# A change to a kernel

A Trainium2 kernel in raw Bass. Each change is traced through the code before it is run; then its result is given, and at the end why.

## The inputs

From the reference program:

~~~python
D_MODEL = 1024
BATCH = 1
SEQ = 1024
DEPTH = 1
N_META = 16
HGRN_HEAD_V = 128
HGRN_WIDTH = D_MODEL // 2
HGRN_HEADS = HGRN_WIDTH // HGRN_HEAD_V
HGRN_EXPAND = 128
HGRN_KDIM = HGRN_HEADS * HGRN_EXPAND
CHUNK = 64
POOL_WINDOWS = (2, 4, 8, 16)
POOL_GROUPS = len(POOL_WINDOWS)
POOL_WIDTH = D_MODEL // 2
POOL_GROUP_DIM = POOL_WIDTH // POOL_GROUPS
D_FF = 2816
CONV_WIDTH = 3
EPS = 1e-6
LOG_FLOOR = 1e-30
SPLITS = (HGRN_KDIM, HGRN_KDIM, HGRN_WIDTH, HGRN_WIDTH, POOL_WIDTH, D_MODEL, D_MODEL)
IN_COLS = sum(SPLITS)
ATT_HEADS = 8
ATT_KV_HEADS = 2
ATT_HEAD_DIM = 64
ATT_GROUP = ATT_HEADS // ATT_KV_HEADS
WINDOW = 128
BLOCK = 128
ML_HEADS = 4
ML_HEAD_DIM = 128
ML_CHUNK = 64
CONV_WIDTH_2 = 4
MEM_LEN = 256
X_HEADS = 4
X_HEAD_DIM = 128
N_GROUPS = 4
EXPERTS_PER_GROUP = 8
N_EXPERTS = N_GROUPS * EXPERTS_PER_GROUP
TOP_K = 2
D_EXPERT = 512
MOE_BLOCK = 128
ATT_Q = ATT_HEADS * ATT_HEAD_DIM
ATT_KV = ATT_KV_HEADS * ATT_HEAD_DIM
ML_W = ML_HEADS * ML_HEAD_DIM
def setup_inputs(seed=0):
    out = dict(first_inputs(seed))
    for name, value in second_inputs(seed + 1).items():
        if name != "x":
            out[name + "_2"] = value
    return out
def setup_inputs(seed=0):
    import zlib
    import numpy as np
    out = dict(_drawn_inputs(seed))
    spreads = {}
    factors = {'ffn_conv_b': 3.187,
     'conv_b_2': 7.349,
     'att_sinks_2': 3.051,
     'norm_att_out_2': 5.505,
     'norm_ml_out_2': 5.01,
     'norm_cross_2': 8.0,
     'norm_mem_2': 8.0,
     'norm_ffn_2': 4.099,
     'b_router_group_2': 5.819,
     'b_router_expert_2': 6.589,
     'norm_final_2': 2.815}
    for name, (base, spread) in spreads.items():
        noise = np.random.default_rng([zlib.crc32(name.encode()), seed]).standard_normal(out[name].shape)
        drawn = base * np.exp(spread * noise) if base else spread * noise
        out[name] = __import__('jax').numpy.asarray(drawn.astype(out[name].dtype))
    for name, factor in factors.items():
        out[name] = (out[name] * factor).astype(out[name].dtype)
    return out
~~~

## The kernel

This version passes the check below. Parts that the changes do not touch are left out, as marked.

~~~python
from contextlib import ExitStack
import concourse.bass as bass
from concourse import mybir
F32 = mybir.dt.float32
F32R = mybir.dt.float32r
I32 = mybir.dt.int32
U32 = mybir.dt.uint32
ALU = mybir.AluOpType
ACT = mybir.ActivationFunctionType
AX = mybir.AxisListType
ds = bass.ds
P = 128
D = 1024
KD = D // P
SEQ = 1024
# ... lines 16 to 20 left out
TAPS = 3
LIVE = SEQ + TAPS - 1
FIRST = WIDE - LIVE
DFF = 2816
KF = DFF // P
# ... lines 26 to 34 left out
LIVES = ((0, 342), (342, 342), (684, 342))
SEQS = ((0, 512), (512, 512))
# ... lines 37 to 48 left out
MAXB = 2 * SEQ // P + NE
PAIRS = 63
ROUTER = NG + NE
def sems(ctx, nc, stage, names):
    return [nc.alloc_semaphore(name=f"{stage}_{n}") for n in names.split()]
# ... lines 54 to 57 left out
def buffer(ctx, nc, name, shape, dt=F32, side="left"):
    return ctx.enter_context(nc.sbuf_tensor(name, shape, dt, side=side))
# ... lines 60 to 92 left out
        self.loaded0, self.loaded1, self.hi_made, self.lo_made = sems(ctx, nc, name, "w_in0 w_in1 w_hi w_lo")
        self.raw, self.hi, self.lo = raw, hi, lo
        self.used = used
# ... lines 96 to 98 left out
    def high(self, act, n, s, round_):
        loads = 16
        act.wait_ge((self.loaded0, self.loaded1)[s], loads * round_ + loads)
        act.wait_ge(self.used, free(n))
        act.copy(self.hi[:, s, :, :], self.raw[:, s, :, :]).then_inc(self.hi_made, 1)
    def low(self, pool, n, s):
        pool.wait_ge(self.hi_made, n + 1)
        pool.tensor_tensor(self.lo[:, s, :, :], self.raw[:, s, :, :], self.hi[:, s, :, :], ALU.subtract).then_inc(self.lo_made, 1)
# ... lines 107 to 125 left out
def stage_load(nc, ctx, A, K, bank, h0, u, h0_dram, v_d, raw, w_in, early):
    (meta_in, gain_in, rows_in, rows_zero, ident_zero, ident_made, eps_made, made, turned, squared, rstd_made, scaled, x_turned, xn_turned, low_kept,
     high_kept, u_hi, u_lo, stored, first_hi, wv_hi, wv_lo, vmm, v_kept, v_out0, v_out1, zeros_made, zeros_out) = sems(
# ... lines 129 to 135 left out
    uh, ul = u
# ... lines 137 to 386 left out
def stage_hgrn_in(nc, ctx, A, K, bank, u, q_d, k_d, lf_d, raw, wh, wl, w_in, early):
    hi_made, lo_made, mm, taken, lb_made, chain, small, fixed, logged, q_out0, q_out1, kf_made, kf_out0, kf_out1 = sems(
# ... lines 389 to 442 left out
            def high(n):
                act.wait_ge(w_in[n % 2], 16 * (n // 2) + 16)
                if n >= 4:
                    act.wait_ge(mm, n - 1)
                act.copy(wh[:, n % 2, :, :], raw[:, n % 2, :, :]).then_inc(hi_made, 1)
# ... lines 448 to 479 left out
            def low(n):
                dve.wait_ge(hi_made, n - 1)
                dve.tensor_tensor(wl[:, n % 2, :, :], raw[:, n % 2, :, :], wh[:, n % 2, :, :], ALU.subtract).then_inc(lo_made, 1)
# ... lines 483 to 530 left out
    (w0, w1, hi_made, lo_made, dmm, kept, sig_out0, sig_out1, pool_chain, pooled, pool_out, pool_in, proj_in) = sems(
        ctx, nc, "g", "w0 w1 hi_made lo_made dmm kept sig_out0 sig_out1 pool_chain pooled pool_out pool_in proj_in")
# ... lines 533 to 680 left out
            def low(n):
                dve.wait_ge(hi_made, n + 1)
                dve.tensor_tensor(wl[:, n % 2, :, :], raw[:, n % 2, :, :], wh[:, n % 2, :, :], ALU.subtract).then_inc(lo_made, 1)
# ... lines 684 to 790 left out
            def high(n):
                act.wait_ge(w_in[n % 2], 16 * (n // 2))
                act.copy(wh[:, n % 2, :, :], raw[:, n % 2, :, :]).then_inc(hi_made, 1)
# ... lines 794 to 842 left out
     mm, b_made, a_made, z_made, z_hi, z_lo, out_in, out_hi_made, out_lo_made) = sems(
# ... lines 844 to 938 left out
            def high(n):
                act.wait_ge(w_in[n % 2], 16 * (n // 2) + 16)
                if n >= 2:
                    act.wait_ge(mm, NP * (n - 1))
                act.copy(wh[:, n % 2, :, :], raw[:, n % 2, :, :]).then_inc(hi_made, 1)
# ... lines 944 to 993 left out
            def low(n):
                dve.wait_ge(hi_made, n + 1)
                dve.tensor_tensor(wl[:, n % 2, :, :], raw[:, n % 2, :, :], wh[:, n % 2, :, :], ALU.subtract).then_inc(lo_made, 1)
# ... lines 997 to 1055 left out
def stage_project(nc, ctx, A, K, bank, name, weights, tiles_in, x, y, acc, splits, h, h_load, raw, w_in, out_raw, wh, wl, first_done, sq):
    mm, kept, squared, added, h_in0, h_in1 = sems(ctx, nc, name, "mm kept squared added h_in0 h_in1")
    h_in = (h_in0, h_in1)
# ... lines 1059 to 1061 left out
    with ExitStack() as inner:
# ... lines 1063 to 1107 left out
        def _(act):
            act.sem_inc(squared, 2)
            def square(n, s):
                act.wait_ge(kept, ready(n))
                act.wait_ge(added, free(n))
                act.activation(sq[:, s, :], y[:, ds(n, 1), 0:cols], ACT.Square).then_inc(squared, 1)
            act.sem_inc(wt.hi_made, 2)
# ... lines 1115 to 1123 left out
        def _(pool):
            pool.sem_inc(added, 2)
            pool.sem_inc(wt.lo_made, 4)
            for n in range(KD):
# ... lines 1128 to 1131 left out
                pool.wait_ge(squared, ready(n))
                if n == 0:
                    pool.tensor_copy(acc[:, :], sq[:, 0, :]).then_inc(added, 1)
# ... lines 1135 to 1153 stand in the diff
    cw, cb = VEC["conv_w"], VEC["conv_b"]
    gain = [vec[:, VEC["mix_post"] + k:VEC["mix_post"] + k + 1] for k in range(KD)]
    after = [vec[:, VEC["ffn_pre"] + k:VEC["ffn_pre"] + k + 1] for k in range(KD)]
    uh, ul = u
    NL = len(LIVES)
# ... lines 1159 to 1166 stand in the diff
    u2, c12, c22 = (t[:, 576 + j * BANK:576 + (j + 1) * BANK] for j in range(3))
    tw = temps[0]
    quads = lambda ap: ap.rearrange("p (k n) -> p k n", k=KH)
    rstd, token = g, acc
    with nc.Block() as block:
        def ring(b, q):
            return b[:, q % 4 // 2, q % 2 * KH:q % 2 * KH + KH, :]
# ... lines 1174 to 1180 stand in the diff
            if n in PLAIN:
                e, half = order(n)[i]
            elif i in (0, 4, 5):
                e, half = ((0, 0), (0, 1), (1, 1))[(0, 4, 5).index(i)]
            else:
                return quads(tw[:, {2: 0, 1: 1, 3: 2, 6: 3}[i], :]), None
            return raw[:, n % 2, e, half * KH:half * KH + KH, :], n
        def released(engine, q):
            n = tile_of(q)
            i = q - first_operand(n)
# ... lines 1191 to 1205 stand in the diff
            else:
# ... lines 1207 to 1213 stand in the diff
                if n >= 2:
                    raw_read(sp, n - 2)
                for e in range(2):
                    sp.dma_start(raw[:, n % 2, e, :, :], sources[e][:, :, n * P:(n + 1) * P]).then_inc(w_in[n % 2], 16)
            def store(n):
                sp.wait_ge(inner_made, n + 1)
# ... lines 1220 to 1222 left out
            for k in range(KD):
                sp.wait_ge(h_made, k + 1)
                sp.dma_start(h_store[:, k, :], h(k)).then_inc(stored, 16)
            load(3)
            store(0)
            for n in range(2, KF):
                if n + 2 < KF:
                    load(n + 2)
                if n == KF - 1:
                    raw_read(sp, n - 1)
                    sp.wait_ge(pmm, PRODUCTS * len(FAST) - 1)
# ... lines 1234 to 1236 left out
            raw_read(sp, KF - 1)
            down.load(sp, 2)
            down.load(sp, 3)
        @block.gpsimd
        def _(pool):
# ... lines 1242 to 1266 stand in the diff
            def three(out, q, k, xh, xl, first, last):
                pe.matmul(out, ring(wh, q)[:, k, :], xh, start=first, stop=False)
                pe.matmul(out, ring(wh, q)[:, k, :], xl, start=False, stop=False)
                return pe.matmul(out, ring(wl, q)[:, k, :], xh, start=False, stop=last)
            def slot(n, e, half):
                return first_operand(n) + order(n).index((e, half))
            def row_tile(n, k):
                for j, (c, w) in enumerate(LIVES):
                    cols = slice(c, c + w)
# ... lines 1276 to 1281 stand in the diff
                m.then_inc(u_used, 1)
# ... lines 1283 to 1289 stand in the diff
                for j, (c, w) in enumerate(HALVES):
                    cols = slice(c, c + w)
                    for k in range(KH):
                        m = three(bank[at[j]][:, 0:w], q, k, uh[row + k][:, cols], ul[row + k][:, cols], k == 0, k == KH - 1)
                m.then_inc(pmm, 1)
            def summed(q, at, j):
                for k in range(KH):
# ... lines 1297 to 1314 stand in the diff
                pe.wait_ge(lo_made, q + 3)
                if m:
                    pe.wait_ge(c22_made, m)
                summed(q + 2, B5, 0)
                pe.wait_ge(lo_made, q + 4)
# ... lines 1320 to 1326 stand in the diff
                pe.wait_ge(lo_made, q + 6)
                if m:
                    pe.wait_ge(c12_made, m)
                summed(q + 5, B3, 3)
                pe.wait_ge(lo_made, q + 7)
                pe.wait_ge(y_read, m + 1)
                for k in range(KH):
# ... lines 1334 to 1340 stand in the diff
                pe.wait_ge(sq_made, k + 1)
# ... lines 1342 to 1366 stand in the diff
            pe.wait_ge(lo_made, first_operand(KF - 1) + 2)
            pe.wait_ge(p1_kept, last)
            pe.wait_ge(c22_made, last)
            column_tile(KF - 1, 0, LIVES, GATE[KF - 1], 0).then_inc(gmm, 1)
            pe.wait_ge(lo_made, first_operand(KF - 1) + 4)
            pe.wait_ge(g_made, last)
            column_tile(KF - 1, 1, SEQS, UP[KF - 1], TAPS - 1).then_inc(down.tail_mm, 1)
        @block.scalar
        def _(act):
            def high(q):
                source, n = operand(q)
                if n is not None:
                    act.wait_ge(w_in[n % 2], 32 * (n // 2) + 32)
                else:
                    m = tile_of(q)
                    act.wait_ge(t_made, made_of(m, {2: 0, 1: 1, 3: 2, 6: 3}[q - first_operand(m)]))
                if q >= 4:
                    released(act, q - 4)
# ... lines 1385 to 1398 stand in the diff
                act.wait_ge(gmm, std(n) + 1)
                act.wait_ge(conv3, n)
                for j, (c, w) in enumerate(LIVES):
                    x = act.copy(g[:, c:c + w], bank[GATE[n][j]][:, 0:w])
                x.then_inc(g_std, 1)
            def gelu(n):
# ... lines 1405 to 1414 stand in the diff
                    x = act.copy(p1[:, c:c + w], bank[B1[j]][:, 0:w])
                x.then_inc(p1_kept, 1)
                high(q + 4)
                gelu(n - 1)
                for i in range(5, PRODUCTS + 4):
                    high(q + i)
            inverse_root(act, [bank[FIRST_SUMS[j]][:, 0:n] for j, (c, n) in enumerate(LIVES)], [rstd[:, c:c + n] for c, n in LIVES],
# ... lines 1422 to 1424 left out
            for k in range(KD):
                act.wait_ge(h_made, k + 1)
                act.wait_ge(sq_used, free(k))
                act.activation(part[:, k % 2, :], h(k), ACT.Square).then_inc(sq_made, 1)
                act.mul(uh[k], h(k), after[k]).then_inc(u_hi, 1)
            high(4)
            high(5)
            act.wait_ge(sq_used, ready(KD - 1))
# ... lines 1433 to 1457 stand in the diff
            gelu(KF - 2)
            keep_gate(KF - 1)
# ... lines 1460 to 1462 left out
            act.wait_ge(conv3, KF)
            act.activation(part[:, (KF - 1) % 2, 0:SEQ], part[:, (KF - 1) % 2, 0:SEQ], ACT.Gelu_apprx_tanh).then_inc(down.tail_gelu, 1)
        @block.vector
        def _(dve):
            taps = vec[:, cw:cw + TAPS * KF].rearrange("p (j k) -> p j k", j=TAPS)
            def scale(k):
                dve.scalar_tensor_tensor(y[:, k, :], y[:, k, :], gain[k], rstd[:, :], ALU.mult, ALU.mult).then_inc(scaled, 1)
            def add(k):
                dve.wait_ge(scaled, k + 1)
                dve.tensor_tensor(h(k), h(k), y[:, k, :], ALU.add).then_inc(h_made, 1)
            def low(k):
                dve.wait_ge(u_hi, k + 1)
                dve.scalar_tensor_tensor(ul[k], h(k), after[k], uh[k], ALU.mult, ALU.subtract).then_inc(u_lo, 1)
# ... lines 1476 to 1478 left out
            def stream(k):
                dve.wait_ge(stored, 16 * KD)
                dve.wait_ge(u_lo, k + 1)
                dve.wait_ge(sq_made, k + 1)
                dve.scalar_tensor_tensor(h(k), h(k), after[k], token[:, :], ALU.mult, ALU.mult).then_inc(v_made, 1)
            def stream_low(k):
                dve.wait_ge(v_hi, k + 1)
                dve.tensor_tensor(ul[k], h(k), uh[k], ALU.subtract).then_inc(v_lo, 1)
            def sums(kk):
                to = temps[kk % 2]
# ... lines 1489 to 1498 stand in the diff
                dve.tensor_tensor(to[:, 1, :], to[:, 0, :], a0, ALU.subtract).then_inc(s_made, 2)
                dve.wait_ge(s_made, KH * kk + 3)
                dve.tensor_tensor(to[:, 3, :], a1, to[:, 1, :], ALU.subtract).then_inc(s_made, 1)
            def sums_low(kk):
                for j in range(KH):
                    dve.wait_ge(s_hi, KH * kk + j + 1)
                    dve.tensor_tensor(sm[:, kk, 1, j, :], temps[kk % 2][:, j, :], sm[:, kk, 0, j, :], ALU.subtract).then_inc(s_lo, 1)
            def conv(n):
# ... lines 1507 to 1517 stand in the diff
                dve.wait_ge(conv2, n + 1)
# ... lines 1519 to 1534 stand in the diff
                    m = dve.tensor_tensor(half, half, by, ALU.mult)
                m.then_inc(inner_made, 1)
# ... lines 1537 to 1544 stand in the diff
                to, second = quads(tw[:, j, :]), quads(tw[:, (0, 0, 0, 1)[j], :])
                a, b = ((r(1, 0), r(0, 0)), (r(1, 1), second), (r(1, 1), r(1, 0)), (r(0, 1), second))[j]
                if j in (1, 3):
# ... lines 1548 to 1554 stand in the diff
                multiply(n - 1)
                if ahead:
                    combine(n + 1, 0)
                    combine(n + 1, 1)
                dve.wait_ge(pmm, PRODUCTS * m + 3)
                dve.wait_ge(y_read, m + 1)
                dve.wait_ge(inner_made, n)
                dve.tensor_tensor(c12, bank[B5][:, :], u2, ALU.add).then_inc(t3_made, 1)
                dve.wait_ge(pmm, PRODUCTS * m + 4)
                dve.tensor_tensor(u2, bank[B7][:, :], u2, ALU.add).then_inc(t3_made, 1)
                dve.wait_ge(t3_made, 2 * m + 2)
                dve.tensor_tensor(c22, bank[B5][:, :], u2, ALU.add).then_inc(c22_made, 1)
                if ahead:
                    combine(n + 1, 2)
                dve.wait_ge(pmm, PRODUCTS * m + 5)
                for j, (c, w) in enumerate(HALVES):
                    x = dve.tensor_tensor(g[:, c:c + w], bank[B2[j]][:, 0:w], p1[:, c:c + w], ALU.add)
                x.then_inc(g_made, 1)
                if ahead:
                    combine(n + 1, 3)
                dve.wait_ge(pmm, PRODUCTS * m + 6)
                dve.tensor_tensor(c12, bank[B3][:, :], c12, ALU.add).then_inc(c12_made, 1)
# ... lines 1577 to 1621 stand in the diff
            dve.wait_ge(lo_made, first_operand(KF - 1))
            down.sums(dve, 0)
            down.sums(dve, 1)
            conv(KF - 1)
# ... lines 1626 to 1628 left out
HALF_K = KF // 2
# ... lines 1630 to 1639 left out
KEPT_X = ("11",) * 4 + ("00",) * 3
STEPS = PRODUCTS * HALF_K
# ... lines 1642 to 1649 stand in the diff
        self.kept_w = [kept[:, j, :] for j in range(HALF_K)]
        self.kept_x = [kept[:, HALF_K + j, :] for j in range(HALF_K)]
# ... lines 1652 to 1655 left out
        self.first_q = first_operand(KF - 1) + 4
# ... lines 1657 to 1668 left out
    def transfers(self, step):
# ... lines 1670 to 1684 left out
        ahead = step - (5 * HALF_K + 5)
        if 0 <= ahead < HALF_K:
# ... lines 1687 to 1690 left out
    def by_dve(self, step):
        return step // HALF_K in LOW_BY_DVE
# ... lines 1693 to 1698 stand in the diff
            sp.wait_ge(self.x_lo, step - 3)
        if step < HALF_K:
            n = HALF_K + step
# ... lines 1702 to 1704 left out
    def weight_source(self, name, i, step, at):
        return self.kept_w[step % HALF_K] if name == KEPT_W[i] else self.piece(step, at)
    def row_source(self, name, i, step):
        return self.kept_x[step % HALF_K] if name == KEPT_X[i] else self.piece(step, 1)
# ... lines 1709 to 1718 left out
    def sums(self, dve, step):
        i = step // HALF_K
        dve.wait_ge(self.w_in[step % 4], self.landed(step))
        if self.is_sum(step, 0):
# ... lines 1723 to 1725 left out
            dve.tensor_tensor(self.t[step % 2], self.weight_source(a, i, step, 0), self.weight_source(b, i, step, 1), op).then_inc(self.t_made, 1)
        if self.is_sum(step, 1):
            a, b, op = COMBOS[i][1]
            if step >= 2:
                dve.wait_ge(self.x_lo, step - 1)
            dve.tensor_tensor(self.s[step % 2], self.row_source(a, i, step), self.row_source(b, i, step), op).then_inc(self.s_made, 1)
    def weights_high(self, act, step):
        if self.is_sum(step, 0):
            act.wait_ge(self.t_made, self.count(step, 0))
# ... lines 1735 to 1741 stand in the diff
    def rows_high(self, act, step):
        if self.is_sum(step, 1):
            act.wait_ge(self.s_made, self.count(step, 1))
# ... lines 1745 to 1751 stand in the diff
        engine.wait_ge(self.w_hi, step + 1)
        engine.tensor_tensor(self.ring(self.wl, step).rearrange("p k n -> p (k n)"), self.weight_raw(step),
                           self.ring(self.wh, step).rearrange("p k n -> p (k n)"), ALU.subtract).then_inc(made, 1)
    def rows_low(self, dve, step):
# ... lines 1756 to 1762 stand in the diff
        return y[4 * c + p][:, t * BANK:(t + 1) * BANK]
# ... lines 1764 to 1766 left out
    with nc.Block() as block:
        @block.sync
        def _(sp):
            d.load(sp, 4)
            d.load(sp, 5)
            sp.wait_ge(tail_made, 2)
            sp.dma_start(d.hid_d[KF - 1], part[:, last, 0:SEQ]).then_inc(d.hid_out[last], 16)
            for step in range(6, STEPS):
                if step == HALF_K:
                    sp.wait_ge(d.hid_out[0], 16 * HALF_K)
                d.load(sp, step)
                k = step - 5 * HALF_K
                if 0 <= k < KD:
                    sp.dma_start(h[:, k, :], h_load[:, k, :]).then_inc(h_in, 16)
            sp.wait_ge(h_in, 16 * KD)
        @block.tensor
        def _(pe):
            def free_bank(i, p):
# ... lines 1785 to 1788 left out
                if i == 3:
                    pe.wait_ge(folded, p + 1)
                if i == 4:
                    pe.wait_ge(folded, 4 + p + 1)
                if i == 5:
                    pe.wait_ge(folded, 8 + 2 * p + 2)
                if i == 6:
                    pe.wait_ge(folded, 16 + p + 1)
            for step in range(STEPS):
# ... lines 1798 to 1801 left out
                pe.wait_ge(d.x_lo, step + 1)
                for p in range(4):
# ... lines 1804 to 1808 left out
                    m = pe.matmul(out, wl[:, p, :], xh, start=False, stop=j == HALF_K - 1)
                    if j == HALF_K - 1:
# ... lines 1811 to 1819 stand in the diff
                pe.matmul(bank[4 + half][:, :], K["ones"][:, :], acc[:, half * BANK:(half + 1) * BANK], start=True, stop=half == 0)
            for p in range(4):
                pe.wait_ge(squared, 12 + p + 1)
                pe.matmul(bank[5][:, :], K["ones"][:, :], sqs[:, p, :], start=False, stop=p == 3)
        @block.vector
        def _(dve):
            def fold(c, t, p, i, op):
                dve.tensor_tensor(quarter(c, t, p), quarter(c, t, p), bank_of(i, p)[:, :], op).then_inc(folded, 1)
            def evict(i, p):
                dve.wait_ge(mm, 4 * i + p + 1)
                if i == 1:
                    dve.wait_ge(copied, 4 + p + 1)
                    fold(0, 0, p, i, ALU.add)
                elif i == 2:
                    dve.wait_ge(copied, 8 + p + 1)
                    fold(1, 1, p, i, ALU.add)
                elif i == 3:
                    fold(0, 1, p, i, ALU.add)
                    dve.wait_ge(folded, p + 1)
                    fold(0, 0, p, i, ALU.subtract)
                elif i == 4:
                    dve.wait_ge(copied, 12 + p + 1)
# ... lines 1842 to 1915 left out
def stage_in2(nc, ctx, A, K, bank, y, h, h_store, u, qa, ka, va, qk, vm, og, cols, dist, sinks, rows_d):
    (gin0, gin1, w0, w1, misc, g_hi, g_lo, g_used, gmm, sig_made, g_kept, hi_made, lo_made, mm, taken, conv, conv_used, cleared,
     gates_made, rturned, act_rows, rows, aturned, cols_made, rows_out, made, logs, rstd_made, scaled, h_made, sq_made, sq_used, u_hi, u_lo, logs2,
     rstd2, turned2, rcol_made, stored) = sems(
# ... lines 1920 to 1931 left out
    uh, ul = u
    with ExitStack() as inner:
# ... lines 1934 to 1947 left out
        rstd, token = va[:, 1:, :].rearrange("p c t -> p (c t)"), ka[:, P:P + SEQ]
# ... lines 1949 to 2086 left out
            def high(n):
                act.wait_ge(w_in[n % 2], LOADS[n])
                if n < 2:
                    act.wait_ge(gmm, NB)
                else:
                    act.wait_ge(mm, n - 1)
                act.copy(slot(wh, n), slot(raw, n)).then_inc(hi_made, 1)
# ... lines 2094 to 2149 left out
            def low(n):
                dve.wait_ge(hi_made, n + 1)
                dve.tensor_tensor(slot(wl, n), slot(raw, n), slot(wh, n), ALU.subtract).then_inc(lo_made, 1)
# ... lines 2153 to 2260 left out
    (scored, logit, maxed, exped, root, turned, pt_kept, pvmm, small, spread, inverse_kept, scaled, sq_made, sums, logs, rstd_made, placed) = sems(
        ctx, nc, "a", "scored logit maxed exped root turned pt_kept pvmm small spread inverse_kept scaled sq_made sums logs rstd_made placed")
# ... lines 2263 to 2274 left out
    S, T = bank[0:2], bank[2:4]
# ... lines 2276 to 2723 left out
    (w_hi, w_lo, mm, made, u_hi, squared, added, x_hi, x_lo, x_used, first_lo, ha_low, ha_high, hb_low, hb_high) = sems(
        ctx, nc, "wo2", "w_hi w_lo mm made u_hi squared added x_hi x_lo x_used first_lo ha_low ha_high hb_low hb_high")
# ... lines 2726 to 2728 left out
    after = [vec[:, VEC["norm_cross"] + k:VEC["norm_cross"] + k + 1] for k in range(KD)]
# ... lines 2730 to 2824 left out
            def high(n):
                loads = OUT2_LOADS * (n // 2 + 1) if n < TILES else OUT2_LOADS * KD + 16
                act.wait_ge(w_in[n % 2], loads)
                act.wait_ge(mm, free(n))
                act.copy(wh[:, n % 2, :], raw[:, n % 2, :]).then_inc(w_hi, 1)
# ... lines 2830 to 2850 left out
            def low(n):
                pool.wait_ge(w_hi, n + 1)
                pool.tensor_tensor(wl[:, n % 2, :], raw[:, n % 2, :], wh[:, n % 2, :], ALU.subtract).then_inc(w_lo, 1)
# ... lines 2854 to 2866 left out
def stage_cross(nc, ctx, A, K, bank, h, uh, ul, acc, mk, mv, raw, first_hi, first_lo, w_in, wr, br, router_gain):
    (hi_made, lo_made, qmm, q_kept, summed, logs, rstd_made, scales_made, scored, maxed, negmax, exped, inverted, probs, turned,
     pt_kept, omm, co_hi, co_lo, wmm, h_made, router_in) = sems(
# ... lines 2870 to 2877 left out
    with ExitStack() as inner:
# ... lines 2879 to 2915 left out
        def _(pe):
# ... lines 2917 to 2947 left out
            def project(e, t):
# ... lines 2949 to 2960 left out
                w_hi, w_lo = outputs(wh[t // 2])[:, :, c:c + P], outputs(wl[t // 2])[:, :, c:c + P]
                x_hi, x_lo = ([u[:, 0, 2 * j + e, :] for j in range(4)] for u in (uh, ul))
# ... lines 2963 to 3057 left out
            def high(n):
                act.wait_ge(w_in[n % 2], OUT2_LOADS * KD + 16 * (n // 2 + 1))
                if n >= 4:
                    act.wait_ge(qmm, n + 1)
                act.copy(wh[n % 4], raw[:, n % 2, :]).then_inc(hi_made, 1)
# ... lines 3063 to 3109 left out
def stage_route(nc, ctx, A, K, bank, h, gates, assigned, token, table, xn_d, wr, br, gain, raw, pieces_in):
    (turned, x_kept, x_half, lmm, squared, roots, xn_made, stored_a, stored_b, stored_c, stored_d, rmm, cnt, iotas, rows, act_rows, marked, weighed, listed, lt_kept, l_turned) = sems(
        ctx, nc, "r", "turned x_kept x_half lmm squared roots xn_made stored_a stored_b stored_c stored_d rmm cnt iotas rows act_rows marked weighed listed lt_kept l_turned")
    ident, ones, eps, lower = (K[n] for n in ("ident", "ones", "eps", "lower"))
    stored = (stored_a, stored_b, stored_c, stored_d)
# ... lines 3115 to 3119 left out
    with ExitStack() as inner:
# ... lines 3121 to 3130 left out
        both = buffer(inner, nc, "r_both", [P, NB + 1, NE])
        before = buffer(inner, nc, "r_before", [P, NB, NE])
# ... lines 3133 to 3135 left out
        sm = buffer(inner, nc, "r_small", [P, 10, NB])
# ... lines 3137 to 3367 left out
def stage_experts(nc, ctx, A, K, bank, assigned, token, table, xn_d, y_d, raw, pieces_in, h, gates, out):
# ... lines 3369 to 3372 left out
    gathered, stored = (g0, g1), (s0, s1)
    all_stored, gain_in, first, mixed, squared, normed, out_stored = sems(ctx, nc, "o2", "all_stored gain_in first mixed squared normed out_stored")
    loaded = sems(ctx, nc, "o2", " ".join(f"in{r}" for r in range(RAW)))
    ident, eps = K["ident"], K["eps"]
    with ExitStack() as inner:
# ... lines 3378 to 3435 left out
        def _(pool):
            pool.sem_inc(y_stored, 2)
            loops = pool.value_load(table[0:1, PAIRS:PAIRS + 1], min_val=NE // 2 - 1, max_val=MAXB // 2 - 1)
            def index(g, to_, s, from__, b):
                pool.tensor_copy(to_[:, s:s + 1], from__[:, ds(b, 1)]).then_inc(index_made, 1)
                pool.wait_ge(index_made, g)
# ... lines 3442 to 3559 left out
            def high(turn, r, q, fresh=False):
                n = RAW * turn + r
                act.wait_ge(pieces_in[r], 16 * turn + 16)
                if not fresh:
                    act.wait_ge(used, n - SPLIT + 1)
                act.copy(wh[:, q, :], raw[:, r, :]).then_inc(hi_made, 1)
# ... lines 3566 to 3619 left out
            def low(turn, r, q):
                dve.wait_ge(hi_made, RAW * turn + r + 1)
                dve.tensor_tensor(wl[:, q, :], raw[:, r, :], wh[:, q, :], ALU.subtract).then_inc(lo_made, 1)
# ... lines 3623 to 3684 left out
def program(nc, A, out):
# ... lines 3686 to 3696 left out
    with ExitStack() as ctx:
        K = constants(ctx, nc)
        buffer(ctx, nc, "edge", [P, 2 * LINE - 8], side="right")
        bank = [ctx.enter_context(nc.psum_tensor(f"bank{j}", [P, BANK], F32)) for j in range(8)]
        before = nc.snapshot_sems()
# ... lines 3702 to 3733 left out
        with ffn:
# ... lines 3735 to 3737 left out
            with ExitStack() as squared:
# ... lines 3739 to 3752 left out
                sm = buffer(squared, nc, "f_sums", [P, KD // 2, 2, KD // 2, BANK], F32R)
# ... lines 3754 to 3759 left out
                token = buffer(ctx, nc, "token", [P, MAXB + 2], I32, side="right")
# ... lines 3761 to 3785 left out
        with memory:
            uh, ul = (buffer(memory, nc, n, [P, 2, KD, BANK], F32R) for n in ("u_cross_hi", "u_cross_lo"))
# ... lines 3788 to 3822 left out
~~~

## The check

Each version is built for the chip and then run in the instruction-level simulator with its race detector on. The run must end, and the outputs must be finite and agree with the reference within bounds. A version can fail by a data race, a semaphore race, a deadlock, NaN or inf, wrong values, a read of memory that it has not written, or a refusal by the build. The simulator fills memory that was never written with NaN and refuses most reads of bytes that still belong to an earlier tile.

## Change 1, to the kernel above

~~~diff
--- before.py
+++ after.py
@@ -1135,19 +1135,20 @@
                 else:
                     pool.wait_ge(added, ready(n - 1))
                     pool.tensor_tensor(acc[:, :], acc[:, :], sq[:, n % 2, :], ALU.add).then_inc(added, 1)
-PLAIN = (0, 1, 2, KF - 1)
+PLAIN = (0, 1, 2, 3, KF - 1)
+FAST_FROM = 4
 QUARTERS = ((0, 0), (1, 0), (0, 1), (1, 1))
 IN_TURN = ((0, 0), (0, 1), (1, 0), (1, 1))
 PRODUCTS = 7
 HALVES = ((0, 258), (258, 256))
 def first_operand(n):
-    return 4 * n if n < 3 else 12 + PRODUCTS * (n - 3)
+    return 4 * n if n < FAST_FROM else 4 * FAST_FROM + PRODUCTS * (n - FAST_FROM)
 def stage_ffn(nc, ctx, A, K, bank, y, acc, h, h_store, u, hid_d, hid_out, raw, w_in, wh, wl, g, t, part, down_raw, sm, down):
     (hi_made, lo_made, gmm, umm, pmm, g_kept, g_std, conv1, conv2, conv3, gelu_made, weighed, inner_made, logs, rstd_made, scaled,
-     h_made, sq_made, sq_used, u_hi, u_lo, u_used, logs2, rstd2, stored, v_made, v_hi, v_lo, v_lo2, s_made, s_hi, s_lo, s_lo2,
+     h_made, sq_made, sq_used, u_hi, u_lo, u_used, logs2, rstd2, stored, v_made, v_hi, v_lo, s_made, s_hi, s_lo,
      t_made, p1_kept, y_read, t3_made, c22_made, c12_made, c21_made, g_made) = sems(
         ctx, nc, "f", "hi_made lo_made gmm umm pmm g_kept g_std conv1 conv2 conv3 gelu_made weighed inner_made logs rstd_made scaled "
-        "h_made sq_made sq_used u_hi u_lo u_used logs2 rstd2 stored v_made v_hi v_lo v_lo2 s_made s_hi s_lo s_lo2 "
+        "h_made sq_made sq_used u_hi u_lo u_used logs2 rstd2 stored v_made v_hi v_lo s_made s_hi s_lo "
         "t_made p1_kept y_read t3_made c22_made c12_made c21_made g_made")
     vec, ones, eps = K["vec"], K["ones"], K["eps"]
     sources = [ffn_source(A, e) for e in range(2)]
@@ -1159,8 +1160,8 @@
     KH = KD // 2
     FAST = [n for n in range(KF) if n not in PLAIN]
     B1, B2, B3, B4, B5, B6, B7 = (0, 1), (5, 6), 7, 2, 3, 2, 4
-    GATE = {0: (0, 1, 2), 1: (5, 6, 7), 2: (2, 3, 4), KF - 1: (0, 1, 3)}
-    UP = {0: (3, 4), 1: (0, 1), 2: (5, 6), KF - 1: (4, 5)}
+    GATE = {0: (0, 1, 2), 1: (5, 6, 7), 2: (2, 3, 4), 3: (0, 1, 7), KF - 1: (0, 1, 3)}
+    UP = {0: (3, 4), 1: (0, 1), 2: (5, 6), 3: (5, 6), KF - 1: (4, 5)}
     A_COLS, B_COLS = slice(2, 2 + BANK), slice(2 + BANK, LIVE)
     temps = [down_raw[:, :, :].rearrange("p s (j c) -> p (s j) c", j=2), t[:, 0:4 * BANK].rearrange("p (j c) -> p j c", c=BANK)]
     p1 = t[:, 0:LIVE - BANK]
@@ -1174,7 +1175,7 @@
         def order(n):
             return QUARTERS if n < 2 else IN_TURN
         def tile_of(q):
-            return q // 4 if q < 12 else 3 + (q - 12) // PRODUCTS
+            return q // 4 if q < 4 * FAST_FROM else FAST_FROM + (q - 4 * FAST_FROM) // PRODUCTS
         def operand(q):
             n = tile_of(q)
             i = q - first_operand(n)
@@ -1191,15 +1192,14 @@
             if n < 2:
                 engine.wait_ge(u_used, KD * n + (KH if i < 2 else KD))
             elif n in PLAIN:
-                index = 1 if n == 2 else 2
                 if i < 2:
-                    engine.wait_ge(gmm, 2 + index)
+                    engine.wait_ge(gmm, PLAIN.index(n) + 1)
                 else:
-                    engine.wait_ge(umm, index)
+                    engine.wait_ge(umm, std(n))
             else:
-                engine.wait_ge(pmm, PRODUCTS * (n - 3) + i + 1)
+                engine.wait_ge(pmm, PRODUCTS * (n - FAST_FROM) + i + 1)
         def made_of(n, j):
-            return 4 * (n - 3) + j + 1
+            return 4 * (n - FAST_FROM) + j + 1
         def raw_read(engine, n):
             if n in PLAIN:
                 engine.wait_ge(lo_made, first_operand(n) + 4)
@@ -1207,7 +1207,7 @@
                 engine.wait_ge(lo_made, first_operand(n) + 6)
                 engine.wait_ge(t_made, made_of(n, 3))
         def std(n):
-            return PLAIN.index(n)
+            return PLAIN.index(n) - 1
         @block.sync
         def _(sp):
             def load(n):
@@ -1242,25 +1242,8 @@
             def low(q):
                 pool.wait_ge(hi_made, q + 1)
                 pool.tensor_tensor(ring(wl, q), operand(q)[0], ring(wh, q), ALU.subtract).then_inc(lo_made, 1)
-            def stream_low(k):
-                pool.wait_ge(v_hi, k + 1)
-                pool.tensor_tensor(ul[k], h(k), uh[k], ALU.subtract).then_inc(v_lo2, 1)
-            def sums_low(kk):
-                for j in range(KH):
-                    pool.wait_ge(s_hi, KH * kk + j + 1)
-                    pool.tensor_tensor(sm[:, kk, 1, j, :], temps[kk % 2][:, j, :], sm[:, kk, 0, j, :], ALU.subtract).then_inc(s_lo2, 1)
             pool.wait_ge(lo_made, 4)
-            for q in (4, 5, 6, 7):
-                low(q)
-            for k in range(2, KD):
-                stream_low(k)
-            low(8)
-            low(9)
-            sums_low(0)
-            low(10)
-            low(11)
-            sums_low(2)
-            for q in range(12, first_operand(KF - 1) + 4):
+            for q in range(4, first_operand(KF - 1) + 4):
                 low(q)
         @block.tensor
         def _(pe):
@@ -1276,6 +1259,8 @@
                     m = three(bank[GATE[n][j]][:, 0:w], slot(n, 0, k // KH), k % KH, uh[k][:, cols], ul[k][:, cols], k == 0, k == KD - 1)
                 if k == KD - 1:
                     m.then_inc(gmm, 1)
+                if n == 1 and k == 0:
+                    pe.wait_ge(g_kept, 1)
                 for j, (c, w) in enumerate(SEQS):
                     cols = slice(TAPS - 1 + c, TAPS - 1 + c + w)
                     m = three(bank[UP[n][j]][:, 0:w], slot(n, 1, k // KH), k % KH, uh[k][:, cols], ul[k][:, cols], k == 0, k == KD - 1)
@@ -1283,7 +1268,11 @@
             def column_tile(n, e, splits, banks, shift):
                 for j, (c, w) in enumerate(splits):
                     cols = slice(shift + c, shift + c + w)
+                    if n == 2 and e == 0 and j == 1:
+                        pe.wait_ge(inner_made, 1)
                     for k in range(KD):
+                        if n == 2 and e == 0 and j == 0:
+                            pe.wait_ge(v_lo, k + 1)
                         m = three(bank[banks[j]][:, 0:w], slot(n, e, k // KH), k % KH, uh[k][:, cols], ul[k][:, cols], k == 0, k == KD - 1)
                 return m
             def whole(q, at, row):
@@ -1297,18 +1286,16 @@
                     m = three(bank[at][:, :], q, k, sm[:, k, 0, j, :], sm[:, k, 1, j, :], k == 0, k == KH - 1)
                 m.then_inc(pmm, 1)
             def seven(n):
-                m, q = n - 3, first_operand(n)
+                m, q = n - FAST_FROM, first_operand(n)
                 pe.wait_ge(lo_made, q + 1)
                 if m == 0:
-                    pe.wait_ge(inner_made, 2)
+                    pe.wait_ge(g_std, 2)
                 else:
                     pe.wait_ge(p1_kept, m)
                 whole(q, B1, 0)
                 pe.wait_ge(lo_made, q + 2)
                 if m == 0:
-                    pe.wait_ge(g_std, 2)
-                    pe.wait_ge(s_lo, 2 * KH)
-                    pe.wait_ge(s_lo2, 2 * KH)
+                    pe.wait_ge(s_lo, 4 * KH)
                 else:
                     pe.wait_ge(c21_made, m)
                 summed(q + 1, B6, 1)
@@ -1320,7 +1307,7 @@
                 summed(q + 3, B7, 2)
                 pe.wait_ge(lo_made, q + 5)
                 if m == 0:
-                    pe.wait_ge(inner_made, 3)
+                    pe.wait_ge(inner_made, 4)
                 else:
                     pe.wait_ge(g_made, m)
                 whole(q + 4, B2, KH)
@@ -1334,7 +1321,6 @@
                     row = KH + k
                     last = three(bank[B4][:, :], q + 6, k, uh[row][:, B_COLS], ul[row][:, B_COLS], k == 0, k == KH - 1)
                 last.then_inc(pmm, 1)
-            pe.wait_ge(lo_made, 4)
             pe.wait_ge(logs, NL)
             pe.sem_inc(sq_used, 2)
             for k in range(KD):
@@ -1342,25 +1328,27 @@
                 for j, (c, n) in enumerate(LIVES):
                     m = pe.matmul(bank[5 + j][:, 0:n], ones[:, :], part[:, k % 2, c:c + n], start=k == 0, stop=k == KD - 1)
                 m.then_inc(sq_used, 1)
+                if k == 0:
+                    pe.wait_ge(lo_made, 4)
                 pe.wait_ge(u_lo, k + 1)
                 row_tile(0, k)
             pe.wait_ge(logs2, NL)
             pe.wait_ge(lo_made, 6)
-            pe.wait_ge(g_kept, 1)
             for k in range(KD):
-                if k < 2:
-                    pe.wait_ge(v_lo, k + 1)
-                else:
-                    pe.wait_ge(v_lo2, k - 1)
                 if k == KH:
                     pe.wait_ge(lo_made, 8)
                 row_tile(1, k)
             pe.wait_ge(lo_made, 10)
-            pe.wait_ge(inner_made, 1)
             column_tile(2, 0, LIVES, GATE[2], 0).then_inc(gmm, 1)
             pe.wait_ge(lo_made, 12)
-            pe.wait_ge(g_std, 1)
+            pe.wait_ge(g_kept, 2)
             column_tile(2, 1, SEQS, UP[2], TAPS - 1).then_inc(umm, 1)
+            pe.wait_ge(lo_made, 14)
+            pe.wait_ge(inner_made, 2)
+            column_tile(3, 0, LIVES, GATE[3], 0).then_inc(gmm, 1)
+            pe.wait_ge(lo_made, 16)
+            pe.wait_ge(inner_made, 3)
+            column_tile(3, 1, SEQS, UP[3], TAPS - 1).then_inc(umm, 1)
             for n in FAST:
                 seven(n)
             last = len(FAST)
@@ -1385,14 +1373,13 @@
                 act.copy(ring(wh, q), source).then_inc(hi_made, 1)
             def stream_high(k):
                 act.wait_ge(v_made, k + 1)
-                act.wait_ge(u_used, k + 1)
+                act.wait_ge(u_used, KD + k + 1)
                 act.copy(uh[k], h(k)).then_inc(v_hi, 1)
             def sums_high(kk):
                 for j in range(KH):
                     act.wait_ge(s_made, 4 * KH if kk == KH - 1 else KH * kk + j + 1)
                     if kk >= 2:
-                        act.wait_ge(v_lo, 2)
-                        act.wait_ge(v_lo2, KD - 2)
+                        act.wait_ge(v_lo, KD)
                         act.wait_ge(s_made, 2 * KH)
                     act.copy(sm[:, kk, 0, j, :], temps[kk % 2][:, j, :]).then_inc(s_hi, 1)
             def keep_gate(n):
@@ -1405,10 +1392,10 @@
                 act.wait_ge(conv3, n + 1)
                 act.activation(part[:, n % 2, 0:SEQ], part[:, n % 2, 0:SEQ], ACT.Gelu_apprx_tanh).then_inc(gelu_made, 1)
             def fast(n):
-                m, q = n - 3, first_operand(n)
+                m, q = n - FAST_FROM, first_operand(n)
                 act.wait_ge(pmm, PRODUCTS * m + 1)
                 if m == 0:
-                    act.wait_ge(s_lo, 2 * KH)
+                    act.wait_ge(s_lo, 4 * KH)
                 else:
                     act.wait_ge(g_made, m)
                 for j, (c, w) in enumerate(HALVES):
@@ -1433,25 +1420,31 @@
             inverse_root(act, [bank[5 + j][:, 0:n] for j, (c, n) in enumerate(LIVES)], [token[:, c:c + n] for c, n in LIVES],
                          eps[:, 0:1], logs2, rstd2)
             act.preload_act_table(ACT.Gelu_apprx_tanh)
-            stream_high(0)
-            stream_high(1)
             high(6)
             high(7)
-            for k in range(2, KD):
+            for k in range(3):
                 stream_high(k)
+            gelu(0)
+            stream_high(3)
             high(8)
             high(9)
-            gelu(0)
-            sums_high(0)
-            keep_gate(1)
+            for k in range(4, KD):
+                stream_high(k)
             high(10)
             high(11)
+            sums_high(0)
+            gelu(1)
+            keep_gate(2)
             sums_high(1)
-            gelu(1)
+            high(12)
+            high(13)
+            gelu(2)
             sums_high(2)
             sums_high(3)
-            keep_gate(2)
-            for q in range(12, 16):
+            keep_gate(3)
+            high(14)
+            high(15)
+            for q in range(16, 20):
                 high(q)
             for n in FAST:
                 fast(n)
@@ -1489,10 +1482,8 @@
                 a0, b0, a1, b1 = h(kk)[:, A_COLS], h(kk)[:, B_COLS], h(KH + kk)[:, A_COLS], h(KH + kk)[:, B_COLS]
                 if kk == 0:
                     dve.wait_ge(v_made, KD)
-                if kk == 2:
-                    dve.wait_ge(s_lo2, KH)
-                if kk == 3:
-                    dve.wait_ge(s_lo, KH)
+                if kk >= 2:
+                    dve.wait_ge(s_lo, KH * (kk - 1))
                 dve.tensor_tensor(to[:, 0, :], b0, b1, ALU.add).then_inc(s_made, 1)
                 dve.tensor_tensor(to[:, 2, :], a0, b0, ALU.subtract)
                 dve.wait_ge(s_made, KH * kk + 1)
@@ -1507,11 +1498,13 @@
                 p = part[:, n % 2, 0:SEQ]
                 if n >= 2:
                     dve.wait_ge(hid_out[n % 2], 16 * (n // 2))
-                if n in PLAIN[1:]:
+                if n < 2:
+                    dve.wait_ge(g_kept, n + 1)
+                elif n in PLAIN:
                     dve.wait_ge(g_std, std(n))
-                elif n:
-                    dve.wait_ge(g_made, n - 2)
-                    dve.wait_ge(c21_made, n - 2)
+                else:
+                    dve.wait_ge(g_made, n - FAST_FROM + 1)
+                    dve.wait_ge(c21_made, n - FAST_FROM + 1)
                 dve.tensor_scalar(p, g[:, 0:SEQ], taps[:, 0, n:n + 1], vec[:, n + cb:n + cb + 1], ALU.mult, ALU.add).then_inc(conv1, 1)
                 dve.wait_ge(conv1, n + 1)
                 dve.scalar_tensor_tensor(p, g[:, 1:SEQ + 1], taps[:, 1, n:n + 1], p, ALU.mult, ALU.add).then_inc(conv2, 1)
@@ -1519,16 +1512,15 @@
                 dve.scalar_tensor_tensor(p, g[:, 2:SEQ + 2], taps[:, 2, n:n + 1], p, ALU.mult, ALU.add).then_inc(conv3, 1)
             def multiply(n):
                 dve.wait_ge(gelu_made, n + 1)
-                if n == 0:
-                    dve.tensor_tensor(part[:, 0, 0:SEQ], part[:, 0, 0:SEQ], token[:, TAPS - 1:LIVE], ALU.mult).then_inc(weighed, 1)
-                    dve.wait_ge(weighed, 1)
                 if n < 2:
+                    dve.tensor_tensor(part[:, n, 0:SEQ], part[:, n, 0:SEQ], token[:, TAPS - 1:LIVE], ALU.mult).then_inc(weighed, 1)
+                    dve.wait_ge(weighed, n + 1)
                     dve.wait_ge(u_used, KD * n + KD)
                 elif n in PLAIN:
-                    dve.wait_ge(umm, std(n) - 1)
+                    dve.wait_ge(umm, std(n))
                 else:
-                    dve.wait_ge(c12_made, n - 2)
-                    dve.wait_ge(c22_made, n - 2)
+                    dve.wait_ge(c12_made, n - FAST_FROM + 1)
+                    dve.wait_ge(c22_made, n - FAST_FROM + 1)
                 for j, (c, w) in enumerate(SEQS):
                     half = part[:, n % 2, c:c + w]
                     by = bank[UP[n][j]][:, 0:w] if n in PLAIN else (c12, c22)[j]
@@ -1537,8 +1529,8 @@
             def combine(n, j):
                 if j == 0:
                     dve.wait_ge(w_in[n % 2], 32 * (n // 2) + 32)
-                if n == 3:
-                    dve.wait_ge(s_lo2, 2 * KH)
+                if n == FAST_FROM:
+                    dve.wait_ge(s_lo, 4 * KH)
                 else:
                     dve.wait_ge(lo_made, first_operand(n - 1) + (2, 1, 3, 6)[j] + 1)
                 r = lambda e, half: raw[:, n % 2, e, half * KH:half * KH + KH, :]
@@ -1548,7 +1540,7 @@
                     dve.wait_ge(t_made, made_of(n, (0, 0, 0, 1)[j]))
                 dve.tensor_tensor(to, a, b, ALU.subtract).then_inc(t_made, 1)
             def fast(n, ahead):
-                m = n - 3
+                m = n - FAST_FROM
                 dve.wait_ge(pmm, PRODUCTS * m + 2)
                 dve.wait_ge(p1_kept, m + 1)
                 dve.tensor_tensor(u2, bank[B6][:, :], p1[:, 2:LIVE - BANK], ALU.add).then_inc(y_read, 1)
@@ -1577,45 +1569,58 @@
                 dve.wait_ge(pmm, PRODUCTS * m + 7)
                 dve.tensor_tensor(g[:, LIVE - BANK:LIVE], bank[B4][:, :], u2, ALU.add).then_inc(c21_made, 1)
                 conv(n)
+            def keep_gate(n):
+                dve.wait_ge(gmm, n + 1)
+                if n:
+                    dve.wait_ge(conv3, n)
+                for j, (c, w) in enumerate(LIVES):
+                    x = dve.tensor_tensor(g[:, c:c + w], bank[GATE[n][j]][:, 0:w], token[:, c:c + w], ALU.mult)
+                x.then_inc(g_kept, 1)
             dve.wait_ge(rstd_made, NL)
             scale(0)
             add(0)
             for q in range(4):
                 first_low(q)
+            low(0)
             for k in range(1, KD):
                 scale(k)
-                if k == 1:
-                    low(0)
                 add(k)
                 if k > 1:
                     low(k - 1)
             low(KD - 1)
             dve.wait_ge(rstd2, NL)
             dve.wait_ge(h_made, KD)
-            stream(0)
+            keep_gate(0)
+            for k in range(4):
+                stream(k)
+            conv(0)
+            stream(4)
+            stream(5)
             stream_low(0)
-            dve.wait_ge(gmm, 1)
-            for j, (c, w) in enumerate(LIVES):
-                m = dve.tensor_tensor(g[:, c:c + w], bank[GATE[0][j]][:, 0:w], token[:, c:c + w], ALU.mult)
-            m.then_inc(g_kept, 1)
-            stream(1)
+            stream(6)
             stream_low(1)
-            for k in range(2, KD):
-                stream(k)
-            dve.wait_ge(g_kept, 1)
-            conv(0)
+            stream(7)
+            for k in range(2, 5):
+                stream_low(k)
+            multiply(0)
+            for k in range(5, KD):
+                stream_low(k)
+            keep_gate(1)
+            conv(1)
             sums(0)
-            multiply(0)
             sums(1)
-            conv(1)
+            multiply(1)
+            sums_low(0)
             sums_low(1)
+            conv(2)
             sums(2)
-            multiply(1)
+            multiply(2)
             sums(3)
+            sums_low(2)
             sums_low(3)
             for j in range(4):
-                combine(3, j)
-            conv(2)
+                combine(FAST_FROM, j)
+            conv(3)
             for n in FAST:
                 fast(n, n + 1 in FAST)
             multiply(KF - 2)
@@ -1642,8 +1647,8 @@
 LOW_BY_DVE = (0, 1, 6)
 class Down:
     def __init__(self, ctx, nc, w, hid_d, hid_out, raw, sums, kept, x, wh, wl):
-        (self.t_made, self.s_made, self.w_hi, self.w_lo_dve, self.w_lo_pool, self.x_hi, self.x_lo, self.used, self.tail_mm, self.tail_gelu) = sems(
-            ctx, nc, "d", "t_made s_made w_hi w_lo_dve w_lo_pool x_hi x_lo used tail_mm tail_gelu")
+        (self.t_made, self.s_made, self.w_hi, self.w_lo_dve, self.w_lo_pool, self.x_hi, self.x_lo, self.used, self.mm, self.tail_mm, self.tail_gelu) = sems(
+            ctx, nc, "d", "t_made s_made w_hi w_lo_dve w_lo_pool x_hi x_lo used mm tail_mm tail_gelu")
         self.w_in = sems(ctx, nc, "d", "w_in0 w_in1 w_in2 w_in3")
         self.w, self.hid_d, self.hid_out = w, hid_d, hid_out
         self.raw, self.wh, self.wl = raw, wh, wl
@@ -1693,6 +1698,12 @@
     def weights_ready(self, engine, step):
         made = self.w_lo_dve if self.by_dve(step) else self.w_lo_pool
         engine.wait_ge(made, sum(self.by_dve(n) == self.by_dve(step) for n in range(step + 1)))
+    def multiplied(self, engine, step):
+        i, j = divmod(step, HALF_K)
+        if j == HALF_K - 1:
+            engine.wait_ge(self.mm, 4 * (i + 1))
+        else:
+            engine.wait_ge(self.used, (HALF_K - 1) * i + j + 1)
     def load(self, sp, step):
         if step >= 4:
             self.weights_ready(sp, step - 4)
@@ -1735,7 +1746,7 @@
         else:
             act.wait_ge(self.w_in[step % 4], self.landed(step))
         if step >= 4:
-            act.wait_ge(self.used, step - 3)
+            self.multiplied(act, step - 4)
         elif step >= 2:
             act.wait_ge(self.tail_mm, 1)
         act.copy(self.ring(self.wh, step).rearrange("p k n -> p (k n)"), self.weight_raw(step)).then_inc(self.w_hi, 1)
@@ -1745,7 +1756,7 @@
         else:
             act.wait_ge(self.w_in[step % 4], self.landed(step))
         if step >= 5:
-            act.wait_ge(self.used, step - 4)
+            self.multiplied(act, step - 5)
         act.copy(self.xh[step % 5], self.row_raw(step)).then_inc(self.x_hi, 1)
     def weights_low(self, engine, step):
         made = self.w_lo_dve if self.by_dve(step) else self.w_lo_pool
@@ -1756,7 +1767,8 @@
         dve.wait_ge(self.x_hi, step + 1)
         dve.tensor_tensor(self.xl[step % 5], self.row_raw(step), self.xh[step % 5], ALU.subtract).then_inc(self.x_lo, 1)
 def stage_down(nc, ctx, K, bank, d, part, y, acc, sqs, h, h_load):
-    mm, copied, folded, squared, added, h_in, tail_made = sems(ctx, nc, "d", "mm copied folded squared added h_in tail_made")
+    copied, folded, squared, added, h_in, tail_made = sems(ctx, nc, "d", "copied folded squared added h_in tail_made")
+    mm = d.mm
     UP_LAST = (4, 5)
     last = (KF - 1) % 2
     def quarter(c, t, p):
@@ -1811,9 +1823,6 @@
                         m.then_inc(mm, 1)
                 if j < HALF_K - 1:
                     m.then_inc(d.used, 1)
-                else:
-                    pe.wait_ge(mm, 4 * (i + 1))
-                    pe.sem_inc(d.used, 1)
             pe.wait_ge(added, 12)
             pe.wait_ge(folded, 28)
             for half in range(2):
~~~

### Trace

1. The diff, in order.
- `PLAIN` gains tile 3. `FAST_FROM = 4` enters `first_operand`, `tile_of`, `made_of`, and the `m` of `seven` and both `fast`.
- `v_lo2` and `s_lo2` go.
- `GATE` gains 3: banks (0,1,7). `UP` gains 3: banks (5,6).
- `released` waits on `gmm` for `PLAIN.index(n) + 1` and on `umm` for `std(n)`. `std` becomes `PLAIN.index(n) - 1`.
- Pool keeps only `low(4..)`.
- PE: new waits on `g_kept`, `v_lo`, `inner_made`. Tile 3 is added.
- ScalarE: `stream_high` waits on `u_used` at `KD + k + 1`. Its body is reordered, with `keep_gate(2)` and `keep_gate(3)`.
- VectorE: a local `keep_gate` for tiles 0 and 1, streams and sums reordered, and `token` applied for n < 2.
- Down stage: `mm` moves into `Down`. `multiplied` replaces the `used` increment at the end of each product.

2. Operand numbering. `first_operand` gives 0, 4, 8, 12, 16, then 23. `tile_of(15)` = 3, `tile_of(16)` = 4, `tile_of(23)` = 5. `made_of(4, 0)` = 1. The numbering agrees, and the first fast tile starts at operand 16, the start of the pool/act ranges for it.

3. Tile 1 now multiplies the unscaled u instead of v. Could `stream_high(0)` overwrite `uh[0]` too soon? It waits `u_used` >= 9, which `row_tile(1, 0)` raises. `stream_low(k)` waits `v_hi`, so `ul` is also behind that read. Tile 2 waits `v_lo` k + 1 before each k of its first split. Later splits and tile 3 follow on PE. The gate of tile 1 is multiplied by `token` in the VectorE `keep_gate`, and its up half in `multiply(1)`. The values close.

4. Banks before tile 2. The gate of tile 0 is in 0,1,2, and its up half in 3,4. The gate of tile 1 is in 5,6,7, after `logs2`. Its up half in 0,1 waits `g_kept` 1. Tile 2's gate in bank 2 follows that wait. Banks 3,4 wait `inner_made` 1, raised by `multiply(0)`. The up half of tile 2 in 5,6 waits `g_kept` 2. Tile 3's gate in 0,1,7 waits `inner_made` 2, and bank 7 was freed by `g_kept` 2. Its up half in 5,6 waits `inner_made` 3. PE writes are covered against earlier readers here.

5. Now the consumers of `gmm`. It is incremented by `row_tile(0)` to 1, `row_tile(1)` to 2, `column_tile(2, 0)` to 3, `column_tile(3, 0)` to 4, and the last tile to 5. In `released`, n = 2 needs `PLAIN.index(2) + 1` = 3, and n = 3 needs 4. Both match. The VectorE `keep_gate` needs n + 1, so 1 and 2. Both match.

6. The ScalarE `keep_gate` is printed outside the hunks, unchanged: `act.wait_ge(gmm, std(n) + 1)`, then `act.wait_ge(conv3, n)`, then copies `bank[GATE[n][j]]` into `g`. Before, `std(1)` = 1 gave 2, `std(2)` = 2 gave 3, and `std(KF - 1)` = 3 gave 4. Each was the finished gate. Now `std(2)` = 1 gives 2, `std(3)` = 2 gives 3, and `std(KF - 1)` = 3 gives 4. The needed values are 3, 4 and 5. Each wait is one short.

7. Does another ScalarE wait cover the missing count for tile 2? The queue before it is `high(10)`, `high(11)`, `sums_high(0)`, `gelu(1)`. `high(10)` releases operand 6 and `high(11)` operand 7, both with `u_used` 16, the end of tile 1. `sums_high(0)` waits `s_made` 1 to 4, from `sums(0)` on VectorE, which follows `v_made`, `keep_gate(1)` and `conv(1)`. `gelu(1)` waits `conv3` 2, and so does `keep_gate(2)`. None depends on the matmuls of `column_tile(2, 0)`. `high(12)`, which would wait `gmm` 3, stands after `keep_gate(2)`.

8. Could an indirect path through VectorE imply it? `conv(1)` waits `g_kept` 2, hence `gmm` 2. `sums(0)` needs only its own streams and the load of `h`. Pool's `low` needs `hi_made`. Nothing returns a signal from tile 2's gate. So ScalarE reads banks 2, 3 and 4 with no order against PE's writes into them. The Trainium skill's PSUM page says a TensorE write and a ScalarE read on the same bank and quadrant at once collide, and that PSUM is to be semaphore-guarded by bank and quadrant.

9. Tile 3 is similar. `keep_gate(3)` waits `gmm` 3, while `column_tile(3, 0)` raises 4. Before it stand `gelu(2)`, `sums_high(2)` and `sums_high(3)`, with `high(12)` and `high(13)` giving only `gmm` 3. `sums(2)` and `sums(3)` need `s_lo` and tile 2's earlier work. Banks 0, 1 and 7 are also unguarded. The last tile has `gmm` 4, already true from tile 3, against writes into 0, 1 and 3.

10. Does a deadlock come before this? `g_std` counts 1, 2, 3 for tiles 2, 3 and KF-1, and `conv` waits `std(n)` = 1, 2, 3, which match. `umm` 1 and 2 match `std`. `sums_low(1)` needs `sums_high(1)`, placed after `keep_gate(2)`, whose wait is met early. `multiply(2)` needs `gelu(2)`, after `high(13)`, which needs `gmm` 3. PE reaches that after `inner_made` 1. PE's last half of tile 3 needs `inner_made` 3, which depends on none of PE's later work. `seven` waits `s_lo` 4*KH = 16, and four `sums_low` calls raise 16. No cycle appears.

11. Down stage. `multiplied` for j < HALF_K - 1 waits `(HALF_K - 1) * i + j + 1`, the number of remaining `used` increments. At j = 10 it waits `mm` 4*(i + 1), the four bank completions of that product. For step 10 that is `mm` 4, and for step 11 it is `used` 11. Both are exact, and the removed `sem_inc` has no remaining reader of its old count among the printed lines.

12. Weighing. Renumbering `std` fixed the `g_std` and `umm` users but lowered the ScalarE gate wait by one. The missing order exists on every schedule, and the detector meets it at tile 2's gate. Wrong or stale values would only follow from it. The forecast is an unordered PSUM access between PE and ScalarE, on banks 2, 3 and 4.

Verdict before the run: it fails with a data race (chance of passing: 3 in 100).

### Result

The version failed with a data race.

~~~text
PsumBankConflict: PSUM bank conflict (core 0): Activation READ(bank2) and the earlier PE WRITE(bank2) both use PSUM bank 2, partitions 0-31, and nothing orders them: the earlier instruction is PE instruction #4568 and engine Activation is only synchronized with PE instructions through #4544.
Prior Instruction I-7884 :  PE Matmult out=[dt.float32@bank2_set:[[512, 128], [1, 342]]] in=[dt.float32r@u_ffn_hi_set+7678:[[8704, 128], [1, 342]], dt.float32r@f_w_lo_set+896:[[2048, 128], [1, 128]]] start_tensor_calc=False stop_tensor_calc=True tile_size=(128, 128) tile_position=(0, 0) 
Current Instruction I-10412 : ACT TensorCopy wait:S[f_conv3]>=2 out=[dt.float32@f_gate_set:[[1088, 128], [1, 342]]] in=[dt.float32@bank2_set:[[512, 128], [1, 342]]] 
~~~

## Trying a fix

Step 6 found this fault. The message's ACT TensorCopy waiting S[f_conv3]>=2 is `keep_gate(2)` reading bank2; PE instruction #4568 is outside the PE instructions through #4544 that its wait covers. `std(n) + 2` supplies 3, 4 and 5.

~~~diff
--- before.py
+++ after.py
@@ -1384,5 +1384,5 @@
                     act.copy(sm[:, kk, 0, j, :], temps[kk % 2][:, j, :]).then_inc(s_hi, 1)
             def keep_gate(n):
-                act.wait_ge(gmm, std(n) + 1)
+                act.wait_ge(gmm, std(n) + 2)
                 act.wait_ge(conv3, n)
                 for j, (c, w) in enumerate(LIVES):
~~~

The wait now reaches the finished gates of tiles 2, 3 and KF - 1. The stronger waits close no cycle: tile 2's gate needs operands 8 and 9, `v_lo` 8 and `inner_made` 1; tile 3's needs operands through 13 and `inner_made` 2, all available before the matching ScalarE call. The `umm`, `g_std` and `s_lo` counts agree. The main risk is a second fault in the reordered sums or the down stage, which the first one hid. Chance of passing: 86 in 100.

The patched version passed the check.

One phrase above needs correcting: the message gives #4544 as the limit for the whole Activation engine, not for this copy's wait. The earlier `high(10)` and `high(11)` wait for `u_used` 16, the end of tile 1, which is later on PE than the `gmm` 2 that `keep_gate(2)` asked for.

The pass confirms that the longer wait cures the fault and that no second one lay behind it in the simulator; the patched version was not run on a chip. The wait asks for just the increment that finishes each gate, so no order is added beyond need and nothing of the change is given up. No hunk was tested alone. The printed lines show no other place to mend, since `released` already uses `PLAIN.index(n) + 1`.

## Why change 1 failed

A copy out of PSUM has to be ordered after the last matmul whose result it needs, by that matmul's increment or by any later signal that implies it. The message and the Trainium skill's PSUM page give the rule: two engines on one bank and quadrant need an order. Before the change `std(n)` was `PLAIN.index(n)`, so `std(n) + 1` named the finished gate. The change made it `PLAIN.index(n) - 1` and left the wait in the ScalarE `keep_gate` as it was, one short. On a chip an overlap raises `PSUM_COLLISION` and returns wrong data, and an early copy reads an unfinished sum; not run.

The trace in hindsight. The forecast was right, by the right cause. Step 6 decided it, and steps 7 and 8 closed the indirect paths.

Step 2 is false in "the start of the pool/act ranges for it": Pool's loop is `range(4, first_operand(KF - 1) + 4)`; only the ScalarE loop starts at 16.

Step 8 is false in "the load of h": `sums(0)` waits for no load. It waits for `v_made`, and the `stream` calls behind that wait for `stored`, the store of h. This does not touch its conclusion.

The short waits of step 9, for tile 3 and the last tile, come from the same line, and the patched version has neither. Step 11 looked for readers of `used` only among the printed lines; the pass of the patched version supports it in the simulator only.

To carry over. When a change redefines an index helper such as `std`, list every caller, including those outside the hunks, and recount each wait against the increment that finishes the data it guards.
